# A change to a kernel

A Trainium2 kernel in raw Bass. Each change is traced through the code before it is run; then its result is given, and at the end why.

## The inputs

From the reference program:

~~~python
D_MODEL = 2048
BATCH = 1
SEQ = 256
DEPTH = 1
MIX_WIDTH = D_MODEL
DIFF_WIDTH = MIX_WIDTH // 2
MLA_WIDTH = MIX_WIDTH - DIFF_WIDTH
DH_DIFF = 64
DV_DIFF = 2 * DH_DIFF
H_DIFF = DIFF_WIDTH // DV_DIFF
QK_NOPE = 128
QK_ROPE = 64
QK_HEAD = QK_NOPE + QK_ROPE
V_MLA = 128
H_MLA = MLA_WIDTH // V_MLA
Q_LORA = 512
KV_LORA = 256
ROPE_THETA = 10000.0
D_FF = ((8 * D_MODEL + 3 * 256 - 1) // (3 * 256)) * 256
REL_BUCKETS = 32
REL_MAX_DIST = 128
Q_BLOCK = 128
EPS = 1e-6
Q_DIFF_COLS = H_DIFF * 2 * DH_DIFF
K_DIFF_COLS = H_DIFF * 2 * DH_DIFF
V_DIFF_COLS = H_DIFF * DV_DIFF
IN_COLS = Q_DIFF_COLS + K_DIFF_COLS + V_DIFF_COLS + Q_LORA + KV_LORA + QK_ROPE
MIX_WIDTH_2 = D_MODEL
GROUP_WIDTH = MIX_WIDTH_2 // 4
HEAD_DIM = 128
N_HEADS_PER_MIXER = GROUP_WIDTH // HEAD_DIM
CHUNK = 128
SHORT_CONV = 3
CONFORMER_CONV = 31
POOL_WINDOWS = (2, 4, 8, 16)
POOL_GROUP = GROUP_WIDTH // len(POOL_WINDOWS)
D_FF_2 = ((8 * D_MODEL // 3 + 255) // 256) * 256
PLE_DIM = 256
def setup_inputs(seed=0):
    out = dict(first_inputs(seed))
    for name, value in second_inputs(seed + 1).items():
        if name != "x":
            out[name + "_2"] = value
    return out
def setup_inputs(seed=0):
    import zlib
    import numpy as np
    out = dict(_drawn_inputs(seed))
    spreads = {}
    factors = {'g_norm1': 8.0,
     'g_q_diff': 8.0,
     'g_k_diff': 8.0,
     'lambda_vecs': 8.0,
     'g_subln': 24.021,
     'g_q_a': 8.0,
     'g_kv_a': 8.0,
     'g_q_mla': 8.0,
     'g_k_mla': 8.0,
     'g_norm2': 7.48,
     'sgu_ln_g_2': 49.6,
     'sgu_ln_b_2': 200.0,
     'sgu_b_2': 37.192,
     'cf_conv_b_2': 86.373,
     'cf_ln_g_2': 200.0,
     'cf_ln_b_2': 200.0,
     'norm_ple_g_2': 200.0,
     'norm_mix_g_2': 5.242,
     'pool_w_2': 3.689,
     'pool_scale_2': 8.0,
     'norm_ffn_g_2': 8.0,
     'p_2': 8.0,
     'w_ple_gate_2': 8.0,
     'w_ple_proj_2': 8.0}
    for name, (base, spread) in spreads.items():
        noise = np.random.default_rng([zlib.crc32(name.encode()), seed]).standard_normal(out[name].shape)
        drawn = base * np.exp(spread * noise) if base else spread * noise
        out[name] = __import__('jax').numpy.asarray(drawn.astype(out[name].dtype))
    for name, factor in factors.items():
        out[name] = (out[name] * factor).astype(out[name].dtype)
    return out
~~~

## The kernel

This version passes the check below. Parts that the changes do not touch are left out, as marked.

~~~python
import math
from contextlib import ExitStack
import concourse.bass as bass
import numpy as np
from concourse import mybir
F32 = mybir.dt.float32
F32R = mybir.dt.float32r
I32 = mybir.dt.int32
ALU = mybir.AluOpType
ACT = mybir.ActivationFunctionType
AX = mybir.AxisListType
P = 128
S = 256
TT = S // P
D = 2048
KT = D // P
NW = 512
PK = 2
UP = KT // PK
DFF = 5632
FFN_STEPS = DFF // NW
RAW, SPLIT, ADA = 6, 3, 4
HEADS = 8
DH = 64
NOPE, ROPE, QK = 128, 64, 192
# ... lines 26 to 45 left out
AHEAD = SPLIT
# ... lines 47 to 71 left out
def stages():
# ... lines 73 to 75 left out
    first, n = {}, 0
    for name, size in sizes:
        first[name] = n
# ... lines 79 to 83 left out
def build(nc, io):
    with ExitStack() as ctx:
# ... lines 86 to 95 left out
        fm_hi = at("fm_hi", 68, [P, KT, S], F32R)
        fm_lo = at("fm_lo", 84, [P, KT, S], F32R)
        gate = at("gate", 100, [P, D])
        ident = at("ident", 108, [P, P])
        ones = at("ones", 108.5, [P, P])
        col_a = at("col_a", 109, [P, P])
        col_b = at("col_b", 109.5, [P, 75])
# ... lines 103 to 112 left out
        ssq = at("ssq", 111, [P, 64])
        rstd = at("rstd", 111.25, [P, 64])
        rtmp = at("rtmp", 111.5, [P, 64])
# ... lines 116 to 127 left out
        qkv = at("qkv", 146, [P, TT, 3072])
        lat = at("lat", 170, [P, TT, 832])
# ... lines 130 to 141 left out
        q_mla = at("q_mla", 68, [P, TT, HEADS, QK])
# ... lines 143 to 162 left out
        part = at("part", 16, [P, 2, 4, S])
# ... lines 164 to 168 left out
        sgu_rows = at("sgu_rows", 104, [P, 4, P])
# ... lines 170 to 174 left out
        p_rows = at("p_rows", 198, [P, TT, S])
# ... lines 176 to 181 left out
        ps = ctx.enter_context(nc.psum_tensor("ps", [P, 8, NW], F32))
# ... lines 183 to 187 left out
        unit_read, down_read = sem("unit_read"), sem("down_read")
        aux_filled, aux_drained = sem("aux_filled"), sem("aux_drained")
# ... lines 190 to 197 left out
        qkv_read, squares = sem("qkv_read"), sem("squares")
        lat_ready, qk_ready, mla_ready = sem("lat_ready"), sem("qk_ready"), sem("mla_ready")
# ... lines 200 to 210 left out
        block2_landed, sgu_masked, p_landed, final_landed = sem("block2_landed"), sem("sgu_masked"), sem("p_landed"), sem("final_landed")
# ... lines 212 to 223 left out
        def sp_block2(sp, piece):
            def units(name, view, order):
                for n, u in enumerate(order):
                    for j in range(UP):
                        p = FIRST[name] + n * UP + j
                        if name == "in2" and (n, j) == (0, RAW):
# ... lines 230 to 232 left out
                            sp.dma_start(sgu_rows[:, :, :], io["sgu_w_2"].rearrange("h t s -> t h s")).then_inc(block2_landed, 16)
# ... lines 234 to 241 left out
            def before_ffn2():
                sp.wait_ge(x_cols, 8)
                sp.dma_start(p_rows[:, :, :], io["p_2"].rearrange("b (t p) c -> p (b t) c", p=P)
                             if len(io["p_2"].shape) == 3 else io["p_2"].rearrange("(t p) c -> p t c", p=P)).then_inc(p_landed, 16)
# ... lines 246 to 257 left out
        def sp_ffn(sp, piece, name, g_view, u_view, d_view, between=None):
# ... lines 259 to 264 left out
            for m in range(2 * UP):
                if m == RAW and between:
                    between()
                elif m == RAW:
                    sp.wait_ge(unit_read, N_OUT1)
# ... lines 270 to 384 left out
        def act_block2(env, operand_hi, squares_x, operand_while):
            act, split, splits, split_body = env
            f = FIRST["in2"]
            def part_split(k, g):
# ... lines 389 to 395 stand in the diff
            splits(f + 16 + AHEAD, f + 44 + AHEAD)
            for t in range(TT):
                act.wait_ge(gelu_in, t + 1)
                act.activation(work[:, t, :], work[:, t, :], ACT.Tanh, scale=GELU_C).then_inc(gelu_tanh, 1)
            splits(f + 44 + AHEAD, f + 58 + AHEAD)
            act.wait_ge(conf_y, 1)
            act.activation(part[:, 1, :, :], conv[:, :, :], ACT.Tanh, scale=0.5).then_inc(conf_silu, 1)
# ... lines 403 to 412 left out
            for u in range(4):
                splits(g + UP * u + AHEAD, g + UP * (u + 1) + AHEAD)
                act.wait_ge(pieces_used, g + UP * (u + 1))
# ... lines 416 to 427 left out
        def act_ffn(env, name, done, operand_while):
            act, split, splits, split_body = env
# ... lines 430 to 437 left out
                last.then_inc(tanh_done, 1)
            def hidden_hi(n):
# ... lines 440 to 446 stand in the diff
            splits(f + UP + AHEAD, f + 2 * UP + AHEAD)
            with act.Fori(0, FFN_STEPS - 1) as i:
                hidden_hi(i + done + 1)
                split_body(i, f + 2 * UP + AHEAD, 24, range(8))
# ... lines 451 to 457 stand in the diff
            def split(p, slot, hi_slot, rounds, width=NW):
                act.wait_ge(raw_landed[slot], rounds)
# ... lines 460 to 462 left out
            def splits(a, b, width=NW):
                for p in range(a, min(b, 370 if STOP == 1 else PIECES)):
                    split(p, p % RAW, p % SPLIT, 16 * (p // RAW + 1), width)
# ... lines 466 to 476 left out
            def sum_squares(n):
                act.activation(y[:, 0, :], x[:, 0, :], ACT.Square, accum_out=ssq[:, 0:1]).then_inc(sumsq_act, 1)
            def squares_x(before, u):
                act.wait_ge(x_cols, before + u + 1)
                cols = slice(u * NW, (u + 1) * NW)
# ... lines 482 to 494 stand in the diff
                    act.activation(y[:, 0, q * NW:(q + 1) * NW], x[:, 0, q * NW:(q + 1) * NW], ACT.Copy,
                                   scale=rstd[:, 0:1]).then_inc(y_scaled, 1)
            act_ffn_env = (act, split, splits, split_body)
# ... lines 498 to 510 left out
            for name, r in (("g_q_diff", 71), ("g_k_diff", 72)):
                act.dma_start(rows_b[r:r + 1, :].rearrange("o (c d) -> o c d", c=2),
                              bass.AP(io[name].tensor, 0, [[0, 1], [0, 2], [1, DH]])).then_inc(small_landed, 16)
# ... lines 514 to 516 left out
            act.dma_start(lam_rows[:, :, :], bass.AP(io["lambda_vecs"].tensor, 0, [[0, P], [DH, 4], [1, DH]])).then_inc(small_landed, 16)
            for dst, name in ((gq_rope, "g_q_mla"), (gk_rope, "g_k_mla")):
                act.dma_start(dst[:, :], bass.AP(io[name].tensor, NOPE, [[0, P], [1, ROPE]])).then_inc(small_landed, 16)
# ... lines 520 to 523 left out
            act.dma_start(rel_dram, rel_rows[:, :].unsqueeze(1).to_broadcast([HEADS, P, 2 * S])).then_inc(rel_stored, 16)
# ... lines 525 to 529 left out
            for q in range(4):
                for t, done in enumerate((y_scaled, y_ready)):
                    act.activation(y[:, t, q * NW:(q + 1) * NW], x[:, t, q * NW:(q + 1) * NW], ACT.Copy,
                                   scale=rstd[:, t:t + 1]).then_inc(done, 1)
            splits(0, AHEAD)
            operand_hi(fm_hi, 4, AUX["h1"])
            splits(AHEAD, 5)
# ... lines 537 to 548 stand in the diff
                end = FIRST["q_b"] + 2 * u + 2 if u < 3 else FIRST["kv_b"] + u - 2
                splits(following, min(74, end + AHEAD))
                following = min(74, end + AHEAD)
                act.wait_ge(pieces_used, end)
                dst, n = (q_mla, u) if u < 3 else (kv_mla, u - 3)
                for t in range(TT):
# ... lines 555 to 564 stand in the diff
                   .then_inc(squares, 1)
            splits(74, 74 + AHEAD)
            def copy_heads(n):
# ... lines 568 to 600 left out
            for s in range(2 * HEADS + 1):
# ... lines 602 to 607 left out
                if 3 <= s < HEADS + 3:
                    n = s - 3
                    act.wait_ge(pv_read, n + 1)
                    for t in range(TT):
                        last = act.activation(qkv[:, t, n * VW:(n + 1) * VW], y[:, t, n * VW:(n + 1) * VW], ACT.Square,
                                              accum_out=ssq[:, 48 + 8 * t + n:49 + 8 * t + n])
# ... lines 614 to 619 left out
            operand_hi(fm_hi, 8, AUX["h2"])
            act_ffn(act_ffn_env, "ffn1", 0, operand_while)
            if STOP != 1:
# ... lines 623 to 632 stand in the diff
                                   ALU.subtract).then_inc(part_lo, 1)
                if k < 2:
                    rests(f + 60 + 2 * k + AHEAD, f + 62 + 2 * k + AHEAD)
            operand_while(FIRST["out2"], UP)
            operand_lo((p_hi, p_lo), 1)
            pool_ffn(rests, rest_loop, "ffn2", operand_while)
            rests(FIRST["ple_p"] + AHEAD, FIRST["ple_g"] + AHEAD)
# ... lines 640 to 648 stand in the diff
            def rest(p, slot, hi_slot, width=NW):
                pool.wait_ge(hi_ready, p + 1)
                pool.tensor_tensor(w_lo[:, slot, :, 0:width], raw[:, slot, :, 0:width], w_hi[:, hi_slot, :, 0:width],
                                   ALU.subtract).then_inc(lo_ready, 1)
            def rests(a, b, width=NW):
                for p in range(a, min(b, 370 if STOP == 1 else PIECES)):
                    rest(p, p % RAW, p % SPLIT, width)
# ... lines 656 to 660 left out
            def operand_lo(dst, banks, start=0):
                for k in range(start, banks):
                    b = counts["stage"]
                    pool.wait_ge(stage_hi, b + 1)
                    pool.tensor_tensor(dst[1][:, 2 * k:2 * k + 2, :].rearrange("p k t -> p (k t)"), stage[:, b % 4, :],
# ... lines 666 to 677 stand in the diff
            pool.wait_ge(pool_step, 1)
            pool.affine_select(out=ident[:, :], in_=ident[:, :], compare_op=ALU.not_equal, fill=1.0, base=0,
                               pattern=[[-1, P]], channel_multiplier=1).then_inc(consts_ready, 1)
            rests(0, AHEAD)
            operand_lo((fm_hi, fm_lo), 4)
            rests(AHEAD, 5)
# ... lines 684 to 692 stand in the diff
                    slot, loads, n, before = ada2_place(q, kt)
                    pool.wait_ge(ada_landed[slot], ADA_LANDED2 + 16 * loads)
                    if kt == 0:
                        pool.wait_ge(aux_drained, AUX["mix1"])
                        pool.tensor_scalar(ada_acc[:, q, :], ada_raw[:, slot, :], c_act[:, 0:1], None, ALU.mult).then_inc(ada_pool_used, 1)
                    else:
                        pool.tensor_scalar(ada_raw[:, slot, :], ada_raw[:, slot, :], c_act[:, kt:kt + 1], None, ALU.mult).then_inc(pool_step, 1)
                        pool.wait_ge(pool_step, 2 + n - len(ADA_POOL))
                        pool.wait_ge(ada_pool_used, before)
# ... lines 702 to 708 left out
        def dve_block2(env):
            dve, link, aux, rsqrt = env["dve"], env["link"], env["aux"], env["rsqrt"]
            mean_to_rstd, x_norm, operand, copy_unit = env["mean_to_rstd"], env["x_norm"], env["operand"], env["copy_unit"]
            f = FIRST["in2"]
            x_norm(1)
            link(dve.memset(padded[:, :, 0:30], 0.0))
# ... lines 715 to 724 stand in the diff
            dve.tensor_tensor(gate_c, gate_c, z[:, :, 2560:3072], ALU.mult).then_inc(conf_ready, 1)
            z_unit(2)
            def pad_in():
# ... lines 728 to 731 left out
                dve.wait_ge(aux_drained, env["counts"]["aux"])
# ... lines 733 to 755 left out
            dve.wait_ge(aux_drained, env["counts"]["aux"])
            dve.tensor_tensor(part[:, 0, :, :], conv[:, :, :], conv[:, :, :], ALU.mult).then_inc(sq_ready, 1)
# ... lines 758 to 779 left out
            dve.tensor_tensor(v, v, sgu_b[:, :].unsqueeze(1).to_broadcast([P, TT, NW]), ALU.add).then_inc(v_ready, 1)
            z_unit(6)
            dve.wait_ge(unit_read, N_OUT1 + 7)
# ... lines 783 to 786 left out
            dve.wait_ge(aux_drained, env["counts"]["aux"])
# ... lines 788 to 801 left out
            dve.wait_ge(aux_drained, env["counts"]["aux"])
            dve.sem_inc(su_ready, 1)
            dve.wait_ge(conf_silu, 1)
            link(dve.tensor_scalar(part[:, 1, :, :], part[:, 1, :, :], 1.0, 0.5, ALU.add, ALU.mult))
            dve.tensor_tensor(part[:, 0, :, :], part[:, 1, :, :], conv[:, :, :], ALU.mult).then_inc(part_ready, 1)
# ... lines 807 to 820 left out
            dve.wait_ge(aux_drained, env["counts"]["aux"])
            dve.sem_inc(part_ready, 1)
            z_unit(7)
            dve.wait_ge(part_lo, 1)
            for k in range(2):
                bank = aux()
                dve.tensor_copy(part[:, 0, 2 * k:2 * k + 2, :].rearrange("p k t -> p (k t)"), bank).then_inc(aux_drained, 1)
            dve.wait_ge(aux_drained, env["counts"]["aux"])
            dve.sem_inc(part_ready, 1)
# ... lines 830 to 832 left out
            dve.wait_ge(aux_drained, env["counts"]["aux"])
            dve.sem_inc(pooled_ready, 1)
# ... lines 835 to 841 left out
            dve.wait_ge(aux_drained, env["counts"]["aux"])
            dve.sem_inc(part_ready, 1)
            for u in range(4):
                dve.wait_ge(pieces_used, FIRST["out2"] + UP * (u + 1))
# ... lines 846 to 848 left out
                last.then_inc(unit_read, 1)
                dve.wait_ge(unit_read, 28 + u)
                dve.sem_inc(x_cols, 1)
# ... lines 852 to 861 left out
            for u in range(4):
# ... lines 863 to 865 left out
                dve.tensor_scalar(e, e, 1.0, 0.5, ALU.add, ALU.mult).then_inc(unit_read, 1)
                dve.wait_ge(unit_read, N_OUT2 + 4 + u + 1)
# ... lines 868 to 877 left out
        def dve_ffn(env, name, done, acc, next_gain):
# ... lines 879 to 897 left out
            def add_down(m, d, end, bank=4):
                dve.wait_ge(pieces_used, end)
                dve.wait_ge(down_read, LEAD + m - 3)
# ... lines 901 to 903 left out
                last.then_inc(down_read, 1)
# ... lines 905 to 917 left out
            if acc is y:
# ... lines 919 to 923 left out
                dve.wait_ge(aux_drained, env["counts"]["aux"])
            for d in range(4):
                m = 4 * (done + FFN_STEPS - 1) + d
                add_down(m, d, f + 2 * d + 2, 0)
                dve.wait_ge(down_read, LEAD + m + 1)
# ... lines 929 to 936 left out
                dve.sem_inc(x_cols, 1)
# ... lines 938 to 941 left out
        def _(dve):
            counts = {"step": 0, "aux": 0, "stage": 0}
            def link(ins):
                counts["step"] += 1
                ins.then_inc(step, 1)
                dve.wait_ge(step, counts["step"])
            def aux():
                b = counts["aux"]
                counts["aux"] += 1
                dve.wait_ge(aux_filled, b + 1)
# ... lines 952 to 959 left out
            def mean_to_rstd(n, width):
                link(dve.tensor_scalar(ssq[:, 0:n], ssq[:, 0:n], 1.0 / width, EPS, ALU.mult, ALU.add))
                rsqrt(rstd[:, 0:n], ssq[:, 0:n], rtmp[:, 0:n])
            def norm_x(n):
                link(dve.scalar_tensor_tensor(y[:, 1, :], x[:, 1, :], 1.0, x[:, 1, :], ALU.mult, ALU.mult,
                                              accum_out=ssq[:, 1:2]))
                dve.wait_ge(sumsq_act, n)
                mean_to_rstd(2, D)
                dve.sem_inc(rstd_ready, 1)
# ... lines 969 to 971 left out
            def x_norm(n):
# ... lines 973 to 978 left out
                dve.sem_inc(rstd_ready, 1)
            def operand(banks, gain, shift=None, start=0):
                for k in range(start, banks):
                    bank = aux()
                    b = counts["stage"]
                    counts["stage"] += 1
                    if b >= 4:
                        dve.wait_ge(stage_lo, b - 3)
                    for e in range(2):
                        kt = 2 * k + e
                        last = dve.tensor_scalar(stage[:, b % 4, e * S:(e + 1) * S], bank[:, e * S:(e + 1) * S],
                                                 gain[:, kt:kt + 1], shift[:, kt:kt + 1] if shift is not None else None,
                                                 ALU.mult, ALU.add if shift is not None else ALU.bypass)
                    last.then_inc(aux_drained, 1)
# ... lines 993 to 1006 left out
            def ada2_piece(q, kt):
                slot, loads, n, before = ada2_place(q, kt)
# ... lines 1009 to 1011 left out
                else:
                    dve.wait_ge(ada_used, ADA2 + before)
# ... lines 1014 to 1024 left out
            def copy_unit(r, end, dst, width=NW, scale=None):
# ... lines 1026 to 1032 left out
                last.then_inc(unit_read, 1)
            env = dict(dve=dve, link=link, aux=aux, gate2=gate2, rsqrt=rsqrt, mean_to_rstd=mean_to_rstd, x_norm=x_norm,
                       operand=operand, copy_unit=copy_unit, counts=counts)
            dve.sem_inc(down_read, LEAD)
# ... lines 1037 to 1063 left out
            dve.sem_inc(aux_drained, 1)
# ... lines 1065 to 1067 left out
            dve.sem_inc(aux_drained, 1)
            link(dve.tensor_scalar(gsub[:, 0:HEADS], col_b[:, 70:71].to_broadcast([P, HEADS]), 1.0 - LAMBDA_INIT, None, ALU.mult))
            dve.wait_ge(small_landed, N_SMALL * 16)
            for a in range(2):
                link(dve.scalar_tensor_tensor(lam_junk[:, :], lam_rows[:, 2 * a, :], 1.0, lam_rows[:, 2 * a + 1, :],
                                              ALU.mult, ALU.mult, accum_out=lam[:, 2 + a:3 + a]))
                dve.sem_inc(lam_ready, 1)
# ... lines 1075 to 1077 left out
            dve.sem_inc(rstd_ready, 1)
# ... lines 1079 to 1112 left out
            dve.wait_ge(unit_read, 2)
# ... lines 1114 to 1119 left out
            for t in range(TT):
                dve.tensor_scalar(lat[:, t, 0:NW], lat[:, t, 0:NW], rstd[:, t:t + 1], None, ALU.mult)
                last = dve.tensor_scalar(lat[:, t, NW:768], lat[:, t, NW:768], rstd[:, 2 + t:3 + t], None, ALU.mult)
            last.then_inc(lat_ready, 1)
            dve.wait_ge(rel_stored, 16)
            for r in range(2, 8):
# ... lines 1126 to 1165 stand in the diff
                dve.tensor_tensor(q_mla[:, t, :, :], q_mla[:, t, :, :], spread(8 * t, QK), ALU.mult)
                link(dve.tensor_tensor(kv_mla[:, t, :, 0:NOPE], kv_mla[:, t, :, 0:NOPE], spread(16 + 8 * t, NOPE), ALU.mult))
            def rope_queries():
# ... lines 1169 to 1189 left out
            def logits(n):
# ... lines 1191 to 1202 left out
                else:
                    link(dve.tensor_reduce(row_max[:, q, 0:2], ps[:, 2 * q, :].rearrange("p (t k) -> p t k", t=TT), AX.X, ALU.max,
                                           negate=True))
                    dve.tensor_scalar(row_max[:, q, 0:2], row_max[:, q, 0:2], QK ** -0.5, None, ALU.mult).then_inc(maxes, 1)
# ... lines 1207 to 1233 left out
            for s in range(2 * HEADS + 2):
# ... lines 1235 to 1237 left out
                    combine(s - 1)
                if s >= 2:
# ... lines 1240 to 1245 stand in the diff
                    rope_queries()
                if s == 4:
                    rope_keys()
                if s == 12:
                    dve.wait_ge(sub_squared, HEADS)
                    link(dve.tensor_scalar(ssq[:, 0:16], ssq[:, 48:64], 1.0 / VW, EPS, ALU.mult, ALU.add))
# ... lines 1252 to 1257 left out
            for u in range(4):
                ada2(ada2_units[u])
                dve.wait_ge(pieces_used, FIRST["out1"] + UP * (u + 1))
                for t in range(TT):
                    last = dve.tensor_tensor(evac2[:, t, :], ps[:, 2 * ((15 + u) % 2) + t, :], gate[:, u * NW:(u + 1) * NW], ALU.mult)
                last.then_inc(unit_read, 1)
                dve.wait_ge(unit_read, 16 + u)
# ... lines 1265 to 1267 left out
            dve.sem_inc(x_ready, 1)
# ... lines 1269 to 1271 left out
            dve.sem_inc(aux_drained, 1)
            link(dve.scalar_tensor_tensor(gain2[:, :], gain2[:, :], 1.0, col_a[:, 64:80], ALU.add, ALU.mult))
            norm_x(2)
            operand(8, gain2, shift2)
            link(dve.memset(y[:, :, :], 0.0))
            dve_ffn(env, "ffn1", 0, y, col_a[:, 112:128])
            if STOP != 1:
                dve_block2(env)
# ... lines 1280 to 1292 stand in the diff
                bank = fill()
                for b in range(4):
                    last = pe.matmul(bank[:, 0:S], ones[:, :], tile[:, b, :], start=b == 0, stop=b == 3)
# ... lines 1296 to 1301 stand in the diff
            z_unit(3)
            z_unit(4)
            z_unit(5)
            pe.wait_ge(tap_done, 4 * CONF_TAPS)
            column_sums(conv)
            z_unit(6)
# ... lines 1308 to 1310 left out
            for t in range(TT):
# ... lines 1312 to 1315 left out
                last.then_inc(aux_filled, 1)
# ... lines 1317 to 1322 left out
            pe.wait_ge(unit_read, N_OUT1 + 8)
            for k in range(2):
# ... lines 1325 to 1330 left out
                last.then_inc(aux_filled, 1)
            pe.wait_ge(pooled_ready, 1)
            for k in range(2):
                bank = fill()
# ... lines 1335 to 1337 left out
                last.then_inc(aux_filled, 1)
            for u in range(4):
# ... lines 1340 to 1348 stand in the diff
            for u in range(4):
                unit(N_OUT2 + 4 + u, fm_hi, fm_lo, KT, FIRST["ple_g"] + UP * u, operand_after=44 if u == 0 else None)
        def pe_ffn(env, name, done, units, aux_before, operand_after):
            pe, product = env["pe"], env["product"]
            f = FIRST[name]
# ... lines 1354 to 1362 stand in the diff
            def turn_hidden(n):
                pe.wait_ge(hidden_ready, n)
                for k in range(4):
                    for t in range(TT):
                        last = pe.transpose(ps[:, 2 + k // 2, k % 2 * S + t * P:k % 2 * S + (t + 1) * P],
                                            hidden[:, t, k * P:(k + 1) * P], ident[:, :])
                last.then_inc(hidden_turned, 1)
            def down(m, p, like, bank=4):
                for d in range(4):
                    if bank or d >= 2:
                        pe.wait_ge(down_read, LEAD + m + d - 1)
# ... lines 1374 to 1384 left out
            pe.wait_ge(down_read, LEAD + 4 * (done + FFN_STEPS - 1))
            if not done:
                pe.wait_ge(ada_used, ADA_DVE + KT)
                env["vector_rows"](0)
            pe.wait_ge(hid_lo_ready, done + FFN_STEPS)
# ... lines 1390 to 1396 stand in the diff
            def fill():
                b = counts["aux"]
                counts["aux"] += 1
                if b >= 4:
                    pe.wait_ge(aux_drained, b - 3)
                return ps[:, 4 + b % 4, :]
            def turn_tiles(banks, src, start=0):
                for k in range(start, banks):
                    bank = fill()
                    for e in range(2):
                        for t in range(TT):
                            last = pe.transpose(bank[:, e * S + t * P:e * S + (t + 1) * P], src(2 * k + e, t), ident[:, :])
                    last.then_inc(aux_filled, 1)
# ... lines 1410 to 1416 left out
            def product(hi, lo, kts, p, banks, width=NW, like=None, operand_after=None, mixers=False, part=None):
                like = p if like is None else like
                for kt in part or range(kts):
                    piece = like + kt // PK
                    tile = MIX_TILES[kt] if mixers else kt
                    if mixers and kt % 4 == 0:
                        pe.wait_ge(part_lo, kt // 4 + 1)
                    if kt % PK == 0:
                        if operand_after is not None:
                            pe.wait_ge(stage_lo, operand_after + kt // 2 + 1)
                        pe.wait_ge(lo_ready, p + kt // PK + 1)
                    wh, wl = w_hi[:, piece % SPLIT, kt % PK, 0:width], w_lo[:, piece % RAW, kt % PK, 0:width]
                    for t in range(TT):
                        h, l = hi[:, tile, t * P:(t + 1) * P], lo[:, tile, t * P:(t + 1) * P]
                        for k, (a, b) in enumerate(((h, wh), (l, wh), (h, wl))):
                            last = pe.matmul(banks[t][:, 0:width], a, b, start=kt == 0 and k == 0, stop=kt == kts - 1 and k == 2)
                    if kt % PK == PK - 1:
                        last.then_inc(pieces_used, 1)
            def unit(r, hi, lo, kts, p, width=NW, operand_after=None, mixers=False):
                if r >= 2:
                    pe.wait_ge(unit_read, r - 1)
                product(hi, lo, kts, p, (ps[:, 2 * (r % 2), :], ps[:, 2 * (r % 2) + 1, :]), width, None, operand_after, mixers)
# ... lines 1439 to 1449 left out
            def vector_rows(group):
                for q in range(4):
# ... lines 1452 to 1455 left out
                    last.then_inc(aux_filled, 1)
            def turn_x(before, u):
                pe.wait_ge(x_cols, before + u + 1)
# ... lines 1459 to 1462 left out
            pe.transpose(ps[:, 3, 0:KT], c_rows[:, :], ident[0:KT, 0:KT]).then_inc(c_turned, 1)
# ... lines 1464 to 1467 left out
            pe.transpose(bank[:, 256:256 + 4 * CONF_TAPS], rows_c[0:4 * CONF_TAPS, :], ident[0:4 * CONF_TAPS, 0:4 * CONF_TAPS])\
              .then_inc(aux_filled, 1)
            bank = fill()
            pe.matmul(bank[0:HEADS, :], rel[:, :], onehot[:, :], start=True, stop=True).then_inc(aux_filled, 1)
# ... lines 1472 to 1477 left out
            product(fm_hi, fm_lo, KT, 0, (ps[:, 0, :], ps[:, 1, :]), operand_after=0, part=range(0, 8))
            pe.wait_ge(ada_used, ADA1)
            quarter_columns(QUARTERS[3]).then_inc(mod_filled, 1)
            product(fm_hi, fm_lo, KT, 0, (ps[:, 0, :], ps[:, 1, :]), operand_after=0, part=range(8, KT))
# ... lines 1482 to 1490 stand in the diff
                unit(8 + u, cq_hi, cq_lo, 4, FIRST["q_b"] + 2 * u, operand_after=8 if u == 0 else None)
            for u in range(4):
                unit(11 + u, ckv_hi, ckv_lo, 2, FIRST["kv_b"] + u, operand_after=10 if u == 0 else None)
            def turn_heads(n):
                if n == 0:
                    pe.wait_ge(aux_drained, counts["aux"])
                    pe.wait_ge(qk_ready, 1)
# ... lines 1498 to 1515 left out
            def head_logits(n):
# ... lines 1517 to 1520 left out
                elif n == 0:
                    pe.wait_ge(unit_read, 15)
# ... lines 1523 to 1576 left out
            vector_columns(bank, KT, 1).then_inc(aux_filled, 1)
            turn_y(2)
            pe_ffn(pe_env, "ffn1", 0, N_OUT1, counts["aux"], 19)
            if STOP != 1:
                pe_block2(pe_env, counts)
STOP = 0
# ... lines 1583 to 1588 stand in the diff
CONSTANTS = {"rel_onehot": rel_onehot, "rope": rope_tables, "pool_m": pool_matrices}
def kernel(**inputs):
    import numpy as _np
# ... lines 1592 to 1605 left out
~~~

## The check

Each version is built for the chip and then run in the instruction-level simulator with its race detector on. The run must end, and the outputs must be finite and agree with the reference within bounds. A version can fail by a data race, a semaphore race, a deadlock, NaN or inf, wrong values, a read of memory that it has not written, or a refusal by the build. The simulator fills memory that was never written with NaN and refuses most reads of bytes that still belong to an earlier tile.

## Change 1, to the kernel above

~~~diff
--- before.py
+++ after.py
@@ -389,7 +389,7 @@
                 act.wait_ge(part_ready, k + 1)
                 act.activation(mix_hi[:, 4 * g:4 * g + 4, :].rearrange("p k t -> p (k t)"),
                                part[:, k % 2, :, :].rearrange("p k t -> p (k t)"), ACT.Copy).then_inc(part_hi, 1)
-            splits(f + AHEAD, f + 16 + AHEAD)
+            splits(f + AHEAD + LATE, f + 16 + AHEAD)
             act.wait_ge(unit_read, N_OUT1 + 2)
             act.activation(work[:, 0, :].rearrange("p (t n) -> p t n", t=TT), z[:, :, 3072:3584], ACT.Tanh,
                            scale=0.5).then_inc(conf_tanh, 1)
@@ -440,7 +440,7 @@
                 act.wait_ge(hidden_turned, n)
                 act.activation(hid_hi[:, :, :].rearrange("p k t -> p (k t)"), ps[:, 2:4, :].rearrange("p b t -> p (b t)"), ACT.Copy)\
                    .then_inc(hid_hi_ready, 1)
-            splits(f + AHEAD, f + UP + AHEAD)
+            splits(f + AHEAD + (LATE if done else 0), f + UP + AHEAD)
             if done:
                 act.wait_ge(rstd_ready, 4)
             gate_tanh(0, f + 8)
@@ -451,7 +451,7 @@
                 gate_tanh(i, i * 24 + f + 24)
                 split_body(i, f + 2 * UP + AHEAD, 24, range(8, 24))
             hidden_hi(done + FFN_STEPS)
-            operand_while(f + 16 + 24 * (FFN_STEPS - 1), 2, 8 if name == "ffn2" else 0, AUX["ple" if name == "ffn2" else "in2"])
+            operand_while(f + 16 + 24 * (FFN_STEPS - 1), 2, 8 if name == "ffn2" else 0, AUX["ple" if name == "ffn2" else "in2"], name != "ffn2")
         @block.scalar
         def _(act):
             counts = {"stage": 0}
@@ -482,13 +482,15 @@
                 for t in range(TT):
                     last = act.activation(y[:, t, cols], x[:, t, cols], ACT.Square, accum_out=x_sq[:, 4 * t + u:4 * t + u + 1])
                 last.then_inc(x_squared, 1)
-            def operand_while(p, unit_pieces, before, bank):
+            def operand_while(p, unit_pieces, before, bank, late=True):
                 splits(p + AHEAD, p + 2 * unit_pieces + AHEAD)
                 for u in range(4):
                     squares_x(before, u)
                     operand_hi(fm_hi, 2 * u + 2, bank, 2 * u)
                     if u < 2:
                         splits(p + (2 + u) * unit_pieces + AHEAD, p + (3 + u) * unit_pieces + AHEAD)
+                    if u == 2 and late:
+                        splits(p + 4 * unit_pieces + AHEAD, p + 4 * unit_pieces + AHEAD + LATE)
             def scale_x(n):
                 act.wait_ge(rstd_ready, n)
                 for q in range(4):
@@ -537,12 +539,15 @@
             operand_hi(fm_hi, 8, AUX["h1"], 4)
             splits(5, 8)
             splits(8, 16, 832 - NW)
-            splits(16, 64 + AHEAD)
+            splits(16, 32 + AHEAD)
             operand_hi(cq_hi, 2, AUX["cq"])
             operand_hi(ckv_hi, 1, AUX["ckv"])
-            act.wait_ge(unit_read, 8)
+            splits(32 + AHEAD, 48 + AHEAD)
+            act.wait_ge(unit_read, 6)
             for t in range(TT):
                 act.activation(y[:, t, :], qkv[:, t, 0:2048], ACT.Square).then_inc(squares, 1)
+            splits(48 + AHEAD, 64 + AHEAD)
+            act.wait_ge(unit_read, 8)
             following = 64 + AHEAD
             for u in range(7):
                 r = 8 + u
@@ -555,10 +560,12 @@
                     last = act.activation(dst[:, t, :, :].rearrange("p h d -> p (h d)")[:, n * NW:(n + 1) * NW],
                                           ps[:, 2 * (r % 2) + t, :], ACT.Copy)
                 last.then_inc(unit_read, 1)
+                if u == 3:
+                    act.wait_ge(unit_read, 11)
+                    act.wait_ge(qkv_read, 1)
+                    for t in range(TT):
+                        act.activation(y[:, t, 0:1536], q_mla[:, t, :, :].rearrange("p h d -> p (h d)"), ACT.Square).then_inc(squares, 1)
             act.wait_ge(unit_read, 15)
-            act.wait_ge(qkv_read, 1)
-            for t in range(TT):
-                act.activation(y[:, t, 0:1536], q_mla[:, t, :, :].rearrange("p h d -> p (h d)"), ACT.Square).then_inc(squares, 1)
             act.wait_ge(qkv_read, 2)
             for t in range(TT):
                 act.activation(y[:, t, 0:1024].rearrange("p (h d) -> p h d", h=HEADS), kv_mla[:, t, :, 0:NOPE], ACT.Square)\
@@ -623,10 +630,11 @@
                 act_block2(act_ffn_env, operand_hi, squares_x, operand_while)
         def pool_block2(pool, rests, rest_loop, operand_lo, operand_while):
             f = FIRST["in2"]
+            rests(f + AHEAD + LATE, f + 12 + AHEAD)
             pool.wait_ge(block2_landed, 5 * 16)
             pool.affine_select(out=sgu_rows[:, :, :], in_=sgu_rows[:, :, :], compare_op=ALU.is_ge, fill=0.0, base=0,
                                pattern=[[0, 4], [-1, P]], channel_multiplier=1).then_inc(sgu_masked, 1)
-            rests(f + AHEAD, f + 60 + AHEAD)
+            rests(f + 12 + AHEAD, f + 60 + AHEAD)
             for k, g in enumerate(MIX_ORDER):
                 pool.wait_ge(part_hi, k + 1)
                 pool.tensor_tensor(mix_lo[:, 4 * g:4 * g + 4, :], part[:, k % 2, :, :], mix_hi[:, 4 * g:4 * g + 4, :],
@@ -640,9 +648,9 @@
             rests(FIRST["ple_g"] + AHEAD, PIECES)
         def pool_ffn(rests, rest_loop, name, operand_while):
             f = FIRST[name]
-            rests(f + AHEAD, f + 16 + AHEAD)
+            rests(f + AHEAD + (LATE if name == "ffn2" else 0), f + 16 + AHEAD)
             rest_loop(f + 16 + AHEAD, FFN_STEPS - 1, 24)
-            operand_while(f + 16 + 24 * (FFN_STEPS - 1), 2)
+            operand_while(f + 16 + 24 * (FFN_STEPS - 1), 2, name != "ffn2")
         @block.gpsimd
         def _(pool):
             counts = {"stage": 0}
@@ -666,12 +674,14 @@
                                        dst[0][:, 2 * k:2 * k + 2, :].rearrange("p k t -> p (k t)"), ALU.subtract)\
                         .then_inc(stage_lo, 1)
                     counts["stage"] += 1
-            def operand_while(p, unit_pieces):
+            def operand_while(p, unit_pieces, late=True):
                 rests(p + AHEAD, p + 2 * unit_pieces + AHEAD)
                 for u in range(4):
                     operand_lo((fm_hi, fm_lo), 2 * u + 2, 2 * u)
                     if u < 2:
                         rests(p + (2 + u) * unit_pieces + AHEAD, p + (3 + u) * unit_pieces + AHEAD)
+                    if u == 2 and late:
+                        rests(p + 4 * unit_pieces + AHEAD, p + 4 * unit_pieces + AHEAD + LATE)
             pool.memset(ident[:, :], 0.0).then_inc(pool_step, 1)
             pool.memset(ones[:, :], 1.0).then_inc(consts_ready, 1)
             pool.memset(unit_gain[:, :], 1.0).then_inc(consts_ready, 1)
@@ -684,9 +694,10 @@
             operand_lo((fm_hi, fm_lo), 8, 4)
             rests(5, 8)
             rests(8, 16, 832 - NW)
-            rests(16, 64 + AHEAD)
+            rests(16, 32 + AHEAD)
             operand_lo((cq_hi, cq_lo), 2)
             operand_lo((ckv_hi, ckv_lo), 1)
+            rests(32 + AHEAD, 64 + AHEAD)
             rests(64 + AHEAD, 74 + AHEAD)
             for kt in range(KT):
                 for q in ADA_POOL:
@@ -715,10 +726,10 @@
             def z_unit(n):
                 u = IN2_ORDER[n]
                 copy_unit(N_OUT1 + n, f + UP * (n + 1), lambda t: z[:, t, u * NW:(u + 1) * NW], scale=x_rstd)
+            z_unit(0)
+            z_unit(1)
             bank = aux()
             dve.tensor_copy(sgu_wt[:, :, :].rearrange("p h t -> p (h t)"), bank).then_inc(aux_drained, 1)
-            z_unit(0)
-            z_unit(1)
             gate_c = work[:, 0, :].rearrange("p (t n) -> p t n", t=TT)
             dve.wait_ge(conf_tanh, 1)
             link(dve.tensor_scalar(work[:, 0, :], work[:, 0, :], 1.0, 0.5, ALU.add, ALU.mult))
@@ -1126,40 +1137,43 @@
                 for m in range(4):
                     gate1(4 * r + m)
                 copy_unit(r, UP * (r + 1), lambda t: qkv[:, t, (r - 2) * NW:(r - 1) * NW])
-            operand(2, col_b[:, 64:68])
-            operand(1, col_b[:, 68:70])
+                if r == 3:
+                    operand(2, col_b[:, 64:68])
+                    operand(1, col_b[:, 68:70])
+                if r == 6:
+                    dve.wait_ge(unit_read, 6)
+                    for t in range(TT):
+                        dve.wait_ge(squares, t + 1)
+                        link(dve.tensor_reduce(ssq[:, t * 32:(t + 1) * 32], y[:, t, :].rearrange("p (g d) -> p g d", d=DH),
+                                               AX.X, ALU.add))
+                    dve.sem_inc(qkv_read, 1)
+                    mean_to_rstd(64, DH)
+                    for t in range(TT):
+                        v = qkv[:, t, 0:2048].rearrange("p (g d) -> p g d", d=DH)
+                        last = dve.tensor_tensor(v, v, rstd[:, t * 32:(t + 1) * 32].unsqueeze(2).to_broadcast([P, 32, DH]), ALU.mult)
+                    last.then_inc(qk_ready, 1)
             dve.wait_ge(gate_landed, 16)
             for q in range(4):
                 bank = aux()
                 dve.tensor_tensor(gate[:, q * NW:(q + 1) * NW], bank, gate[:, q * NW:(q + 1) * NW], ALU.add)\
                    .then_inc(aux_drained, 1)
             for t in range(TT):
-                dve.wait_ge(squares, t + 1)
-                link(dve.tensor_reduce(ssq[:, t * 32:(t + 1) * 32], y[:, t, :].rearrange("p (g d) -> p g d", d=DH),
-                                       AX.X, ALU.add))
-            dve.sem_inc(qkv_read, 1)
-            mean_to_rstd(64, DH)
-            for t in range(TT):
-                v = qkv[:, t, 0:2048].rearrange("p (g d) -> p g d", d=DH)
-                last = dve.tensor_tensor(v, v, rstd[:, t * 32:(t + 1) * 32].unsqueeze(2).to_broadcast([P, 32, DH]), ALU.mult)
-            last.then_inc(qk_ready, 1)
-            dve.wait_ge(unit_read, 15)
-            for t in range(TT):
                 dve.wait_ge(squares, 2 + t + 1)
                 last = dve.tensor_reduce(ssq[:, 8 * t:8 * t + 8], y[:, t, 0:1536].rearrange("p (h d) -> p h d", d=QK), AX.X, ALU.add)
             link(last)
             dve.sem_inc(qkv_read, 1)
-            for t in range(TT):
-                dve.wait_ge(squares, 4 + t + 1)
-                last = dve.tensor_reduce(ssq[:, 16 + 8 * t:24 + 8 * t], y[:, t, 0:1024].rearrange("p (h d) -> p h d", d=NOPE), AX.X, ALU.add)
-            link(last)
-            for t in range(TT):
-                link(dve.scalar_tensor_tensor(rtmp[:, :], lat[:, t, 768:832], 1.0, lat[:, t, 768:832], ALU.mult, ALU.mult,
-                                              accum_out=ssq[:, 32 + t:33 + t]))
-            for t in range(TT):
-                last = dve.tensor_scalar(ssq[:, 16 + 8 * t:24 + 8 * t], ssq[:, 16 + 8 * t:24 + 8 * t], ssq[:, 32 + t:33 + t], None, ALU.add)
-            link(last)
-            mean_to_rstd(32, QK)
+            def latent_sums():
+                for t in range(TT):
+                    dve.wait_ge(squares, 4 + t + 1)
+                    last = dve.tensor_reduce(ssq[:, 16 + 8 * t:24 + 8 * t], y[:, t, 0:1024].rearrange("p (h d) -> p h d", d=NOPE), AX.X, ALU.add)
+                link(last)
+                for t in range(TT):
+                    link(dve.scalar_tensor_tensor(rtmp[:, :], lat[:, t, 768:832], 1.0, lat[:, t, 768:832], ALU.mult, ALU.mult,
+                                                  accum_out=ssq[:, 32 + t:33 + t]))
+                for t in range(TT):
+                    last = dve.tensor_scalar(ssq[:, 16 + 8 * t:24 + 8 * t], ssq[:, 16 + 8 * t:24 + 8 * t], ssq[:, 32 + t:33 + t], None, ALU.add)
+                link(last)
+                mean_to_rstd(32, QK)
             def spread(col, width):
                 return rstd[:, col:col + HEADS].unsqueeze(2).to_broadcast([P, HEADS, width])
             def scale_latent(t):
@@ -1240,6 +1254,8 @@
                     read_pv(s - 2)
                 if s < 2 * HEADS:
                     ada2(ada2_heads[s])
+                if s == 0:
+                    latent_sums()
                 if s in (1, 2):
                     scale_latent(s - 1)
                 if s == 3:
@@ -1280,13 +1296,16 @@
         def pe_block2(env, counts):
             pe, fill, turn_tiles, turn_y, product, unit = (env[k] for k in ("pe", "fill", "turn_tiles", "turn_y", "product", "unit"))
             f = FIRST["in2"]
-            pe.wait_ge(sgu_masked, 1)
-            bank = fill()
-            for h in range(4):
-                last = pe.transpose(bank[:, h * P:(h + 1) * P], sgu_rows[:, h, :], ident[:, :])
-            last.then_inc(aux_filled, 1)
             def z_unit(n):
-                unit(N_OUT1 + n, fm_hi, fm_lo, KT, f + UP * n, operand_after=27 if n == 0 else None)
+                if n == 0:
+                    pe.wait_ge(down_read, LEAD + 4 * FFN_STEPS)
+                    b = 2 * (N_OUT1 % 2)
+                    banks = (ps[:, b, :], ps[:, b + 1, :])
+                    product(fm_hi, fm_lo, KT, f, banks, operand_after=27, part=range(LATE_TILES))
+                    env["turn_x"](0, 3)
+                    product(fm_hi, fm_lo, KT, f, banks, operand_after=27, part=range(LATE_TILES, KT))
+                    return
+                unit(N_OUT1 + n, fm_hi, fm_lo, KT, f + UP * n)
             def token_tiles(tile):
                 return lambda kt, t: tile[:, t, kt * P:(kt + 1) * P]
             def column_sums(tile):
@@ -1296,6 +1315,11 @@
                 last.then_inc(aux_filled, 1)
             z_unit(0)
             z_unit(1)
+            pe.wait_ge(sgu_masked, 1)
+            bank = fill()
+            for h in range(4):
+                last = pe.transpose(bank[:, h * P:(h + 1) * P], sgu_rows[:, h, :], ident[:, :])
+            last.then_inc(aux_filled, 1)
             z_unit(2)
             pe.wait_ge(conf_ready, 1)
             turn_tiles(2, token_tiles(work[:, 0, :].rearrange("p (t n) -> p t n", t=TT)))
@@ -1340,9 +1364,6 @@
                 unit(27 + u, mix_hi, mix_lo, KT, FIRST["out2"] + UP * u, mixers=True)
                 if u:
                     env["turn_x"](4, u - 1)
-            env["turn_x"](4, 3)
-            pe.wait_ge(p_landed, 16)
-            turn_tiles(1, lambda kt, t: p_rows[:, t, kt * P:(kt + 1) * P])
             pe_ffn(env, "ffn2", FFN_STEPS, N_OUT2, counts["aux"], 35)
             for u in range(4):
                 unit(N_OUT2 + u, p_hi, p_lo, 2, FIRST["ple_p"] + u, operand_after=43 if u == 0 else None)
@@ -1354,9 +1375,17 @@
             def gate_up(j, p, like, first):
                 if first:
                     pe.wait_ge(unit_read, units)
+                    if done:
+                        banks = (ps[:, 0, :], ps[:, 1, :])
+                        product(fm_hi, fm_lo, KT, p, banks, NW, like, operand_after, part=range(LATE_TILES))
+                        env["turn_x"](4, 3)
+                        pe.wait_ge(p_landed, 16)
+                        env["turn_tiles"](1, lambda kt, t: p_rows[:, t, kt * P:(kt + 1) * P])
+                        product(fm_hi, fm_lo, KT, p, banks, NW, like, operand_after, part=range(LATE_TILES, KT))
                 else:
                     pe.wait_ge(hidden_ready, j)
-                product(fm_hi, fm_lo, KT, p, (ps[:, 0, :], ps[:, 1, :]), NW, like, operand_after if first else None)
+                if not (first and done):
+                    product(fm_hi, fm_lo, KT, p, (ps[:, 0, :], ps[:, 1, :]), NW, like, operand_after if first else None)
                 if not first:
                     pe.wait_ge(hid_lo_ready, j)
                 product(fm_hi, fm_lo, KT, p + UP, (ps[:, 2, :], ps[:, 3, :]), NW, like + UP)
@@ -1390,7 +1419,8 @@
             p = f + 16 + 24 * (FFN_STEPS - 1)
             down(4 * (done + FFN_STEPS - 1), p, p, 0)
             env["turn_x"](8 if done else 0, 2)
-            env["turn_x"](8 if done else 0, 3)
+            if done:
+                env["turn_x"](8, 3)
         @block.tensor
         def _(pe):
             counts = {"aux": 0}
@@ -1482,9 +1512,10 @@
             unit(1, fm_hi, fm_lo, KT, 8, 832 - NW)
             for r in range(2, 8):
                 unit(r, fm_hi, fm_lo, KT, UP * r)
-            pe.wait_ge(lat_ready, 1)
-            turn_tiles(2, lambda kt, t: lat[:, t, kt * P:(kt + 1) * P])
-            turn_tiles(1, lambda kt, t: lat[:, t, NW + kt * P:NW + (kt + 1) * P])
+                if r == 3:
+                    pe.wait_ge(lat_ready, 1)
+                    turn_tiles(2, lambda kt, t: lat[:, t, kt * P:(kt + 1) * P])
+                    turn_tiles(1, lambda kt, t: lat[:, t, NW + kt * P:NW + (kt + 1) * P])
             pe.wait_ge(ada_used, ADA2)
             vector_rows(0)
             for u in range(3):
@@ -1583,6 +1614,7 @@
 N_SMALL = 30
 N_OUT1, N_OUT2 = 19, 31
 MIX_ORDER = (2, 1, 0, 3)
+LATE, LATE_TILES = 1, 8
 MIX_TILES = [4 * g + k for g in MIX_ORDER for k in range(4)]
 LEAD = 4
 AUX = {"h1": 2, "cq": 10, "ckv": 12, "mix1": 17, "h2": 26, "in2": 38, "ffn2": 63, "p": 71, "ple": 72}
~~~

### Trace

1. Hunks in order.
 - ACT block 2 and ACT ffn: first split shifts by LATE=1.
 - ACT `operand_while`: gains `late`, splitting one more piece after u=2.
 - ACT prologue: cq/ckv operands move after piece 34. First `squares` move after `unit_read` 6, second after u=3.
 - Pool: same LATE shifts. sgu mask moves after piece f+14, cq/ckv after piece 34.
 - DVE block 2: z_unit(0), z_unit(1) precede the `sgu_wt` copy.
 - DVE prologue: operands move to r==3, qk norm to r==6, latent sums to `latent_sums()` at s==0.
 - PE block 2: z_unit(0) is split around `turn_x(0,3)`, banks 2,3; sgu transposes follow z_unit(1).
 - PE ffn2: `turn_x(4,3)` and the p turn move inside the first `gate_up`, banks 0,1.
 - PE prologue: latent turns move after r==3.
 - Constants LATE=1, LATE_TILES=8.

2. Is any piece split twice or skipped? At the ffn1 end, p = f+16+240 and unit_pieces=2, so next f = p+8. ACT covers p+3..p+6, then p+7,p+8, then p+9,p+10 (= f+2), and at u=2 piece f+3. Block 2 resumes at f+AHEAD+LATE = f+4. Pool covers the same range, then f+4..f+14, then f+15 on. For out2, UP=8: p+3..p+18, p+19..p+26, p+27..p+34 = f2+2, then f2+3; ffn2 resumes at f2+4. At the ffn2 end both calls pass `name != "ffn2"` = False, and ple resumes without LATE. ACT's out2 call is left out; Pool's printed one takes the default. Ranges are contiguous.

3. Can the split z_unit(0) deadlock? `part=range(LATE_TILES)` is tiles 0..7, pieces f..f+3. It waits `stage_lo` 28..31, which operand quarters u=0,1 supply (two stages each), and `lo_ready` up to f+4, which needs the late piece. That piece takes hi slot (f+3)%3, the slot of f. PE frees f after `stage_lo` 28 and `down_read`, with no dependence on quarter 3. ACT reaches the late split after quarter 2, whose `turn_x(0,2)` PE issued before z_unit(0). PE then does `turn_x(0,3)`, which feeds quarter 3, and tiles 8..15 wait `stage_lo` 32..35. No cycle.

4. Are banks 2,3 free for z_unit(0)? Old order came from `unit`. The new line is `pe.wait_ge(down_read, LEAD + 4 * FFN_STEPS)` = 48. DVE starts at LEAD=4 and adds one per `add_down`, 44 in all, so 48 means every down result has been read. z_unit(1) is unit 20, banks 0,1; it follows the same wait. Turns go to `ps[:, 4 + b % 4, :]`, so they touch neither accumulating bank. The Trainium skill's PSUM page says a first matmul clears bits only in its own bank and quadrants, so z_unit(0)'s partial sum survives. Closed.

5. Does moving the sgu mask leave a loop? Pool now runs rests f+4..f+14 first. Piece f+14 needs its split, so `pieces_used` f+12, inside z_unit(1); `affine_select` then waits `block2_landed`. PE finishes z_unit(1) only with piece f+15, which Pool makes after the mask. SP issues the sgu DMA at (0, RAW), before piece f+6. Its guards are left out, but before the change they had to be met with no piece of z_unit(0) used, since z_unit(0) followed `sgu_masked`. The new order delays quarter 3, behind pieces already loaded. DVE takes z0, z1, then `aux()`, matching PE's fill order; z2 needs only z0's read. z holds 4096 columns in two token tiles, 32 KiB, so it could not cover `sgu_rows` at 104 without also covering `fm_lo` or `ident`.

6. In ffn2, `counts["aux"]` is now evaluated before `turn_x(4,3)` and the p turn, so `aux_before` is three lower. Could a down matmul in banks 4..7 overwrite an undrained bank? The line using `aux_before` is left out. The split product waits `stage_lo` up to 35+8 = 43, which implies both banks of quarter 3 were drained by DVE and passed through ACT and Pool. For p, Pool's `operand_lo((p_hi, p_lo), 1)` precedes `pool_ffn`, and piece f2+4 is made there. Thus `lo_ready` f2+5, which PE needs for tile 8, follows `stage_hi` of p, which follows the drain of p's bank. All three are drained before gate ends, before any down. The lower number does not open a race.

7. Does the p turn deadlock? `p_landed` needs SP at m=RAW, after six pieces that need only out2 pieces used, then `x_cols` 8. DVE supplies that after unit 30, and PE has already waited `unit_read` 31. Filling order stays 69, 70, 71, as AUX has it. `env["turn_tiles"]` is a name block 2 already takes from the same env. Closed.

8. Prologue latent turn. PE waits `lat_ready` after unit 3; DVE posts it after `unit_read` 2, before its r loop. ACT and Pool have pieces through 34, enough for unit 3 (24..31); then they serve cq, ckv, and continue at 35. DVE drains at r==3 after its copy of unit 3. Indices are unchanged: cq 10,11, ckv 12, `vector_rows` 13..16, stages 8..10. One question remains: cq_hi and its companions are now written while units 4..7 read fm_hi and fm_lo. Their addresses are left out; no printed line shows an overlap.

9. First squares. ACT splits 35..50 (the last needs 48 pieces used, through unit 5), waits `unit_read` 6, and squares columns 0:2048, exactly units 2..5. DVE at r==6 first copies unit 6, pieces 48..55. ACT needs nothing from that copy before the squares, and it then splits 51 on. DVE next waits `squares` 1,2, reduces with a link, and posts `qkv_read` 1. In-place scaling follows ACT's read through `squares`. Units 6,7 write other columns of qkv. Closed both ways.

10. Does q_mla at 68 collide with fm_hi? ACT still waits `unit_read` 8 before its u loop, so unit 7 has been consumed. At u=3 it waits `unit_read` 11 (units 8..10 evacuated) and `qkv_read` 1 before rewriting y, which DVE has read. `squares` reach 4, DVE reads, posts `qkv_read` 2, and only then does ACT write 0:1024. DVE's removed `unit_read` 15 is covered for q_mla by `squares`; ACT keeps its own 15 for kv_mla.

11. `latent_sums` at s==0 waits `squares` 5,6, which ACT issues after `qkv_read` 2 with no wait on attention. It fills ssq 16..33 and uses 0..15 left by the earlier reduction; ACT's sums of squares in the attention loop use ssq 48 up. The y read precedes `read_pv(0)` at s=2. The bodies of `logits` and `ada2` are left out; nothing printed of them touches ssq 0..15.

12. No fault is met. The riskiest new access is the start of z_unit(0) in banks 2,3 ahead of `turn_x(0,3)`, closed by `pe.wait_ge(down_read, LEAD + 4 * FFN_STEPS)`. The lowered `aux_before` is closed by the piece f2+4 chain. What remains is the unprinted addresses of cq and ckv. The forecast is a pass.

Verdict before the run: it passes the check (chance of passing: 84 in 100).

### Result

The version passed the check.

## Why change 1 passed

A near version deadlocked:

~~~text
DeadlockException: Deadlock detected!
simulate(): machine quiescent with 24 timeline(s) still parked — deadlock:
  core 0 I-1025: parked on SemWait { wait: SyncWait { sync_type: semaphore, id: 108, ant_name: Some("pieces_used"), wait_mode: sem_ge_imm, wait_value: Some(371), wait_reg: None }, receive_overhead_ns: 0 }
  core 0 I-2432: parked on SemWait { wait: SyncWait { sync_type: semaphore, id: 108, ant_name: Some("pieces_used"), wait_mode: sem_ge_imm, wait_value: Some(371), wait_reg: None }, receive_overhead_ns: 8 }
[cut]
~~~

From that version to this one:

~~~diff
--- before.py
+++ after.py
@@ -631,8 +631,9 @@
         def pool_block2(pool, rests, rest_loop, operand_lo, operand_while):
             f = FIRST["in2"]
+            rests(f + AHEAD + LATE, f + 12 + AHEAD)
             pool.wait_ge(block2_landed, 5 * 16)
             pool.affine_select(out=sgu_rows[:, :, :], in_=sgu_rows[:, :, :], compare_op=ALU.is_ge, fill=0.0, base=0,
                                pattern=[[0, 4], [-1, P]], channel_multiplier=1).then_inc(sgu_masked, 1)
-            rests(f + AHEAD + LATE, f + 60 + AHEAD)
+            rests(f + 12 + AHEAD, f + 60 + AHEAD)
             for k, g in enumerate(MIX_ORDER):
                 pool.wait_ge(part_hi, k + 1)
@@ -726,8 +727,8 @@
                 u = IN2_ORDER[n]
                 copy_unit(N_OUT1 + n, f + UP * (n + 1), lambda t: z[:, t, u * NW:(u + 1) * NW], scale=x_rstd)
+            z_unit(0)
+            z_unit(1)
             bank = aux()
             dve.tensor_copy(sgu_wt[:, :, :].rearrange("p h t -> p (h t)"), bank).then_inc(aux_drained, 1)
-            z_unit(0)
-            z_unit(1)
             gate_c = work[:, 0, :].rearrange("p (t n) -> p t n", t=TT)
             dve.wait_ge(conf_tanh, 1)
@@ -1296,9 +1297,4 @@
             pe, fill, turn_tiles, turn_y, product, unit = (env[k] for k in ("pe", "fill", "turn_tiles", "turn_y", "product", "unit"))
             f = FIRST["in2"]
-            pe.wait_ge(sgu_masked, 1)
-            bank = fill()
-            for h in range(4):
-                last = pe.transpose(bank[:, h * P:(h + 1) * P], sgu_rows[:, h, :], ident[:, :])
-            last.then_inc(aux_filled, 1)
             def z_unit(n):
                 if n == 0:
@@ -1320,4 +1316,9 @@
             z_unit(0)
             z_unit(1)
+            pe.wait_ge(sgu_masked, 1)
+            bank = fill()
+            for h in range(4):
+                last = pe.transpose(bank[:, h * P:(h + 1) * P], sgu_rows[:, h, :], ident[:, :])
+            last.then_inc(aux_filled, 1)
             z_unit(2)
             pe.wait_ge(conf_ready, 1)
~~~

The easiest break is a wait loop around the late piece. With f = 370 (106 pieces before ffn1, then 11 × 24), the late piece is 373. It takes hi slot 373 % 3 = 1, which piece 370 holds, so its split needs `pieces_used` 371. ACT issues that split inside `operand_while`, and Pool's matching `rests` waits for it through `hi_ready`, before `pool_block2` reaches the sgu mask.

Nothing in PE's way to piece 370 may therefore depend on that mask. Here, up to piece 370, `z_unit(0)` waits only for `down_read`, `stage_lo` and `lo_ready`, and `pe.wait_ge(sgu_masked, 1)` stands after `z_unit(1)`.

The near version had `pe.wait_ge(sgu_masked, 1)` before `z_unit(0)`. PE waited for the mask, Pool for the split of 373, ACT for `pieces_used` 371, and PE alone raises that count. The message shows two instructions parked at exactly 371. One is likely that split; the other is likely SP's load of piece 376, which shares raw slot 4 with 370. The message names no engine, and the split's slot wait is in left-out lines.

The deciding rule comes from the code: a queue runs in order, so a wait placed ahead of the work that feeds it closes a loop. Before change 1 the same early wait was harmless, because Pool had no late piece ahead of the mask and PE's `turn_x(0, 3)` stood before the wait.

On a chip. No chip run of this version is shown, and a pass in the simulator leaves that open.

The trace in hindsight. The forecast was right. Step 3 decided it: the late piece takes the slot of f, and PE frees f "with no dependence on quarter 3". Step 5 adds that the mask precedes piece f+15, which `z_unit(1)` needs.

One sentence of step 4 is false: "Old order came from `unit`". The printed `unit` waits only `unit_read` 18 for unit 19, which says nothing of the down results in banks 2 and 3. The old order came from `turn_x(0, 3)`, which stood before `z_unit(0)` and waits `x_cols` 4, posted by DVE after the last `add_down`; the new `down_read` wait replaces it, so the step's conclusion holds. Neither step 3 nor step 5 says that the early `sgu_masked` wait would itself have closed a loop with the late piece, and step 12 ranks banks 2,3 as riskiest instead.

The pass settles, for the simulator, the doubts on the cq and ckv addresses (step 8), the lowered `aux_before` (step 6) and the guards on SP's sgu DMA (step 5). Steps 2, 5, 6, 8 and 11 rested partly on left-out lines, and said so for the out2 call, the guards, `aux_before`, the addresses, and the bodies of `logits` and `ada2`.

To carry over. When a split is prefetched one piece further than the slot ring allows without a release, find the piece that must be used first, and check that the PE has no wait before it on work queued behind that prefetch on ACT or Pool.
